# A change to a kernel

A Trainium2 kernel in Tile for eight cores. Each change is traced through the code before it is run; then its result is given, and at the end why.

## The inputs

From the reference program:

~~~python
D_MODEL = 2048
BATCH = 1
SEQ = 512
DEPTH = 1
D_SSD = D_MODEL // 2
D_ATT = D_MODEL // 4
D_SC = D_MODEL // 4
D_MIX = D_SSD + D_ATT + D_SC
SSD_HEAD_DIM = 64
SSD_HEADS = D_SSD // SSD_HEAD_DIM
SSD_GROUPS = 2
SSD_HEADS_PER_GROUP = SSD_HEADS // SSD_GROUPS
SSD_STATE = 128
SSD_CONV = 4
SSD_CHUNK = 128
SSD_CONV_DIM = D_SSD + 2 * SSD_GROUPS * SSD_STATE
ATT_HEAD_DIM = 64
ATT_HEADS = D_ATT // ATT_HEAD_DIM
IDX_HEADS = 8
IDX_DIM = 64
TOPK_MAX = 256
Q_BLOCK = 128
REL_BUCKETS = 32
REL_MAX_DIST = 128
SC_GROUPS = 8
SC_CONV = 3
D_FF = 5632
FFN_CONV = 3
NORM_EPS = 1e-6
IN_SIZES = (D_SSD, SSD_CONV_DIM, SSD_HEADS,
            D_ATT, D_ATT, D_ATT,
            IDX_HEADS * IDX_DIM, IDX_DIM, IDX_HEADS,
            D_SC, D_SC, D_SC)
D_IN_PROJ = (D_SSD + SSD_CONV_DIM + SSD_HEADS + 3 * D_ATT
             + IDX_HEADS * IDX_DIM + IDX_DIM + IDX_HEADS + 3 * D_SC)
kernel_name = "hybrid_ssd_dsa_shortconv_block"
~~~

The reference program's inputs, by name, type and shape, before any split over the cores:

~~~text
x: bfloat16 [1, 512, 2048]
norm_mix: bfloat16 [1, 2048]
w_in: bfloat16 [1, 2048, 6232]
ssd_conv_w: bfloat16 [1, 4, 1536]
ssd_conv_b: bfloat16 [1, 1536]
ssd_dt_bias: bfloat16 [1, 16]
ssd_a_log: bfloat16 [1, 16]
ssd_d: bfloat16 [1, 16]
ssd_norm: bfloat16 [1, 1024]
att_q_norm: bfloat16 [1, 64]
att_k_norm: bfloat16 [1, 64]
rel_bias: bfloat16 [32, 8]
sc_conv_w: bfloat16 [1, 3, 512]
w_out: bfloat16 [1, 2048, 2048]
norm_ffn: bfloat16 [1, 2048]
ffn_w_gate: bfloat16 [1, 2048, 5632]
ffn_w_up: bfloat16 [1, 2048, 5632]
ffn_conv_w: bfloat16 [1, 3, 5632]
ffn_w_down: bfloat16 [1, 5632, 2048]
~~~

## The kernel

This version passes the check below. Parts that the changes do not touch are left out, as marked.

~~~python
import contextlib
import math
import ml_dtypes
import numpy as np
import concourse.bass as bass
import concourse.tile as tile
from concourse import mybir
BF = mybir.dt.bfloat16
F32 = mybir.dt.float32
ACTF = mybir.ActivationFunctionType
ALU = mybir.AluOpType
AX = mybir.AxisListType
# ... lines 13 to 16 left out
O_Z, O_XS, O_B, O_C, O_DT = 0, 1024, 2048, 2304, 2560
O_Q, O_K, O_V, O_QI, O_KI, O_W = 2576, 3088, 3600, 4112, 4624, 4688
O_SB, O_SC, O_SH = 4696, 5208, 5720
# ... lines 20 to 26 left out
        "sc_conv_w": (None, None, ALL),
        "w_out": (None, None, ALL),
        "norm_ffn": (None, ALL),
        "ffn_w_gate": (None, None, ALL),
        "ffn_w_up": (None, None, ALL),
        "ffn_conv_w": (None, None, ALL),
        "ffn_w_down": (None, None, ALL),
    }
def _bucket(n):
    n = np.maximum(n, 0)
    large = 16 + (
        np.log(np.maximum(n, 16).astype(np.float32) / np.float32(16)) / np.float32(math.log(8.0)) * np.float32(16)
    ).astype(np.int32)
    return np.where(n < 16, n, np.minimum(large, 31))
def _bf(a):
    return np.ascontiguousarray(a, dtype=np.float32).astype(ml_dtypes.bfloat16)
def _constants(nc):
    c = {}
    p = np.arange(128)
    wide = np.zeros((128, 1200), np.float32)
    wide[:, 0:128] = np.eye(128)
    wide[:, 176:304] = (p[:, None] <= p[None, :])
    wide[:, 304:432] = (p[:, None] // 64 == p[None, :] // 64) / 64.0
    wide[:, 432:560] = 1.0
    wide[:96, 128:176] = (np.arange(96)[:, None] % 48 == np.arange(48)[None, :])
    wide[:, 560:688] = np.eye(128)[::-1]
    wide[:, 688:816] = np.eye(128) * NEG
    wide[0:4, 816:944] = 1.0 / 512
    wide[4:8, 944:1072] = 1.0 / 512
    wide[0:8, 1072:1200] = 1.0 / 2048
    c["bfc"] = nc.inline_tensor(_bf(wide), name="c_bf")
    m2 = np.zeros((128, 129), np.float32)
# ... lines 59 to 72 stand in the diff
    c["onehot"] = nc.inline_tensor(_bf(oh), name="c_onehot")
    m = np.zeros((8, 48, 512), np.float32)
    for core in range(8):
        for b in range(3):
            for i in range(16):
                q = 128 * (b + 1) + 16 * core + i
                m[core, b * 16 + i, q + 1:] = NEG
    c["cmask"] = nc.inline_tensor(_bf(m.reshape(8 * 48, 512)), name="c_cmask")
    return c
def kernel(tc, ins, outs):
    nc = tc.nc
    con = _constants(nc)
# ... lines 85 to 90 stand in the diff
    psum = stack.enter_context(tc.psum_pool(name="psum", bufs=1))
    x = ins["x"][0]
    win = ins["w_in"][0].rearrange("(k p) c -> p k c", p=128)
    info = {
        False: mybir.DependencyInfo(mybir.DependencyClass.NoSync, mybir.DependencyReason.DATA),
        True: mybir.DependencyInfo(mybir.DependencyClass.Sync, mybir.DependencyReason.DATA),
    }
    def after(later, *earlier, sync=False):
        for e in earlier:
            tc.add_manual_dep(later.ins, e.ins.name, info[sync], reason="order")
        return later
    dma = nc.sync.dma_start
    bulk = []
    def load(out, in_, gate=None):
        d = dma(out=out, in_=in_)
        if len(bulk) >= 3:
            after(d, bulk[-3], sync=True)
        if gate is not None:
            after(d, gate, sync=True)
        bulk.append(d)
# ... lines 111 to 118 stand in the diff
    smf2 = P.tile([128, 20], F32, name="smf2")
    x1g = P.tile([128, 2, 8, 512], BF, name="x1g")
    ss2r = P.tile([8, 2, 512], BF, name="ss2r")
    wg = P.tile([128, 16, 640], BF, name="wg")
    wu = P.tile([128, 16, 640], BF, name="wu")
    w5 = P.tile([128, 16, 128], BF, name="w5")
    wo = P.tile([128, 16, 256], BF, name="wo")
    x1T = P.tile([128, 2, 512], BF, name="x1T")
    ident, trib, blk, ones, dup48, flip, negI = (
        bfc[:, 0:128], bfc[:, 176:304], bfc[:, 304:432], bfc[:, 432:560], bfc[0:96, 128:176],
        bfc[:, 560:688], bfc[:, 688:816])
    epsc = m2c[:, 128:129]
    trif = f32c[:, 0:128]
    stack.enter_context(tc.manual_schedule(engines={mybir.EngineType.PE, mybir.EngineType.SP, mybir.EngineType.Pool, mybir.EngineType.Activation}))
    phase1 = contextlib.ExitStack()
    A = phase1.enter_context(tc.sbuf_pool(name="phase1", bufs=1))
    scratch = phase1.enter_context(tc.tile_pool(name="dram", bufs=1, space=bass.MemoryType.DRAM))
    NB = {"acc": 4, "s": 2, "t": 2}
    def bank(tag, shape, dt=F32):
        return psum.tile(shape, dt, tag=tag, bufs=NB[tag], name="ps_" + tag)
    def f2k(shape, name):
        return A.tile(shape, F32, name=name, tag="f2k", bufs=5)
    pre0 = S.preload_act_table_set("natural_log_exp_and_others")
    G.memset(sm[:], 0.0)
    sc = A.tile([128, 256], F32, name="sc")
    sf = A.tile([128, 256], F32, name="sf")
    thr = A.tile([128, 1], F32, name="thr")
    cnt = A.tile([128, 1], F32, name="cnt")
    for a, v in ((sc, NEG), (sf, NEG), (thr, 0.0), (cnt, 0.0)):
        G.memset(a[:], v)
# ... lines 149 to 156 stand in the diff
    ssr = A.tile([128, 8, 4], F32, name="ssr")
    m2r = A.tile([128, 8, 512], BF, name="m2r")
    def e4k(shape, dt, name):
        return A.tile(shape, dt, name=name, tag="e4k", bufs=3)
    xg = e4k([128, 2, 1024], BF, "xg")
    xo, gB = xg[:, 0], xg[:, 1]
# ... lines 163 to 179 stand in the diff
    sem = list(cc.sems)
# ... lines 181 to 230 stand in the diff
        (alog[:], ins["ssd_a_log"][0:1, :].to_broadcast([128, 2])),
        (sm[:, 4:8], scv[bass.ds(1024 + grp * 128, 128), :]),
        (sm[:, 8:12], scv[bass.ds(1280 + grp * 128, 128), :]),
    ]
    for s_ in range(4):
# ... lines 236 to 245 stand in the diff
    dma(out=sm[64:128, 17:18], in_=ins["att_k_norm"].rearrange("o d -> d o"))
    for h in range(2):
        dma(out=sm[64 * h:64 * h + 64, 15:16], in_=ins["ssd_d"][0:1, h:h + 1].to_broadcast([64, 1]))
    dma(out=sm[:, 16:17], in_=ins["ssd_norm"].rearrange("o c -> c o"))
    dma(out=relb[:], in_=ins["rel_bias"][:, :])
    dma(out=onehot[:], in_=con["onehot"][:, :])
    wC = wload("wC", [(O_Q + pid * 64, 64), (O_K + pid * 64, 64)])
    wS = wload("wS", [(O_SB + pid * 64, 64), (O_SC + pid * 64, 64)])
    xc = A.tile([128, 4, 256], BF, name="xc")
    load(xc[:], x[:, bass.ds(pid * 256, 256)].rearrange("(b p) c -> p b c", p=128))
    dma(out=sm2[:, 0:2], in_=ins["norm_ffn"][0].rearrange("(t p) -> p t", p=128))
    fv = ins["ffn_conv_w"][0].rearrange("t c -> c t")
    for i in range(3):
        dma(out=sm2[:, 2 + i:17 + i:3], in_=fv[0:640, i].rearrange("(j p) -> p j", p=128))
    dma(out=sm2[0:64, 17:20], in_=fv[640:704, :])
    wout = ins["w_out"][0]
    for hf in range(2):
# ... lines 263 to 353 stand in the diff
    vt = A.tile([128, 4, 64], BF, name="vt")
    S.copy(vt[:], tv[:])
    best = A.tile([128, 128], F32, name="best")
    for r in range(16):
        bs = best[0:112, 8 * r:8 * r + 8]
        V.max(bs, sc[0:112, :])
        if r < 15:
            V.match_replace(sc[0:112, :], bs, sc[0:112, :], -3e38)
    bB = A.tile([48, 128], F32, name="bB")
    V.tensor_copy(bB[:], best[64:112, :])
    mm_ = A.tile([48, 128], F32, name="mm_")
    V.tensor_tensor(mm_[:], best[0:48, :], bB[:, ::-1], ALU.max)
    V.tensor_reduce(thr[0:48], mm_[:], AX.X, ALU.min)
    V.tensor_copy(thr[64:112], thr[0:48])
    eq = A.tile([112, 256], BF, name="eq")
    ecnt = A.tile([112, 1], F32, name="ecnt")
    pre = A.tile([112, 256], F32, name="pre")
    mk = A.tile([112, 256], BF, name="mk")
    V.tensor_scalar(mm_[:], mm_[:], thr[0:48], 0.0, ALU.is_equal, ALU.add, accum_out=cnt[0:48])
    V.tensor_scalar(eq[:], sf[0:112], thr[0:112], 0.0, ALU.is_equal, ALU.add, accum_out=ecnt[:])
    V.tensor_tensor(cnt[64:112], cnt[0:48], ecnt[0:48], ALU.subtract)
# ... lines 375 to 406 stand in the diff
    gd = scratch.tile([1, 640], BF, name="gd")
# ... lines 408 to 417 stand in the diff
        T.matmul(cbp[:, c, :], lhsT=BT[:, ts], rhs=CT[:, ts], start=True, stop=True)
    cbm = A.tile([128, 4, 128], BF, name="cbm")
    tx = bank("t", [128, 4, 128], BF)
    for c in range(4):
        T.transpose(tx[:, c, :], XT[:, 128 * c:128 * c + 128], ident)
    xdt = A.tile([128, 8, 64], BF, name="xdt")
    for c in range(4):
        for h in range(2):
            S.activation(xdt[:, 2 * c + h, :], tx[:, c, 64 * h:64 * h + 64], ACTF.Copy, scale=dt[:, c, h:h + 1])
    tb = bank("t", [128, 4, 128], BF)
    for c in range(3):
        T.transpose(tb[:, c, :], BT[:, 128 * c:128 * c + 128], ident)
    Bt = A.tile([128, 3, 128], BF, name="Bt")
    S.copy(Bt[:], tb[:, 0:3, :])
    S.copy(cbm[:], cbp[:])
    gw = ins["ffn_w_gate"][0].rearrange("(k p) c -> p k c", p=128)
# ... lines 434 to 447 stand in the diff
    for h in range(2):
# ... lines 449 to 459 stand in the diff
    hst = A.tile([128, 3, 128], F32, name="hst")
    hbf = A.tile([128, 3, 128], BF, name="hbf")
    V.tensor_copy(hst[:, 0, :], stp[:, 0, :])
    for c in (1, 2):
        for h in range(2):
# ... lines 465 to 473 stand in the diff
        hs = slice(64 * h, 64 * h + 64)
        for c in range(4):
            ts = slice(128 * c, 128 * c + 128)
# ... lines 477 to 485 stand in the diff
    yf = f2k([128, 512], "yf")
    V.scalar_tensor_tensor(yf[:], XT[:], smf[:, 15:16], yps[:], ALU.mult, ALU.add)
    V.tensor_tensor(yf[:], yf[:], zs[:], ALU.mult)
    ysq = A.tile([128, 512], BF, name="ysq")
# ... lines 490 to 513 stand in the diff
        lps[b] = bank("acc", [128, 512])
        T.matmul(lps[b][:, :nk], lhsT=qn[:, 128 * b:128 * b + 128], rhs=kn[:, :nk], start=True, stop=False)
        T.matmul(lps[b][:, :nk], lhsT=flip, rhs=Tz[:, 384 - 128 * b:512], start=False, stop=(b == 0))
        if b:
            T.matmul(lps[b][:, :nk], lhsT=negI, rhs=mkr[:, b - 1, :nk], start=False, stop=True)
    pes, sums, nms = [], [], []
    for b in range(4):
        nk = 128 * (b + 1)
        nm = A.tile([128, 1], F32, name=f"nm{b}")
        nms.append(V.tensor_reduce(nm[:], lps[b][:, :nk], AX.X, ALU.max, negate=True))
        pe = f2k([128, 512], "pe")
        sm_ = A.tile([128, 1], F32, name=f"sm{b}")
        S.activation(pe[:, :nk], lps[b][:, :nk], ACTF.Exp, bias=nm[:], accum_out=sm_[:])
        pes.append(pe)
        sums.append(sm_)
    pts, vlast = {}, [nms[1]]
    def order(i):
        after(i, vlast[0])
        vlast[0] = i
        return i
    def pbar(b):
        nk = 128 * (b + 1)
        order(V.reciprocal(sums[b][:], sums[b][:]))
        pb = A.tile([128, 512], BF, name=f"pb{b % 2}")
        order(V.tensor_scalar(pb[:, :nk], pes[b][:, :nk], sums[b][:], None, ALU.mult))
        return pb
    def transp(b, pb, cp=None):
        tp = bank("t", [128, 4, 128], BF)
        for c in range(b + 1):
            T.transpose(tp[:, c, :], pb[:, 128 * c:128 * c + 128], ident)
        pts[b] = A.tile([128, 4, 128], BF, name=f"pt{b % 2}")
        if b < 2:
            order(V.tensor_copy(pts[b][:, 0:b + 1, :], tp[:, 0:b + 1, :]))
        else:
            S.copy(pts[b][:, 0:b + 1, :], tp[:, 0:b + 1, :])
    def pv(b):
        for c in range(b + 1):
            T.matmul(ops_[:, 128 * b:128 * b + 128], lhsT=vt[:, c, :], rhs=pts[b][:, c, :], start=(c == 0), stop=(c == b))
    def put(th):
        ts = slice(256 * th, 256 * th + 256)
        S.copy(m2[0:64, ts], ops_[:, ts])
        send(7 + th, m2r[:, :, ts], m2[:, ts], repeat="R p f -> S p R f")
# ... lines 556 to 559 left out
    def yb(b, gs):
        if b not in ybs:
            ybs[b] = bank("acc", [128, 2, 256])
        for g in gs:
            for k in range(4 * g, 4 * g + 4):
                T.matmul(ybs[b][:, g, :], lhsT=ysr[:, k, 128 * b:128 * b + 128], rhs=wo[:, k, :], start=(k == 4 * g), stop=(k == 4 * g + 3))
    def ycomb(b):
        t = f2k([128, 256], "t")
        S.activation(t[:], ybs[b][:, 0, :], ACTF.Copy, scale=rg[:, 0, b:b + 1])
        order(V.scalar_tensor_tensor(comb[:, b, :], ybs[b][:, 1, :], rg[:, 1, b:b + 1], t[:], ALU.mult, ALU.add))
# ... lines 570 to 575 left out
    scc = bank("s", [128, 512])
    for i, d in enumerate((0, 1, 2)):
        T.matmul(scc[64:128, d:512], lhsT=diag[64:128, 14 - d, 64:128], rhs=scm[64:128, 0:512 - d], start=(i == 0), stop=(i == 2))
    order(V.tensor_reduce(ssg[:], ssr[:].rearrange("p (g r) b -> p g b r", g=2), AX.X, ALU.add))
    pb2 = pbar(2)
    ops_ = bank("s", [64, 512])
    pv(0)
    pv(1)
    order(V.tensor_tensor(m2[64:128, :], scc[64:128], sbs[64:128], ALU.mult))
# ... lines 585 to 593 left out
    S.activation(rg[:], ssg[:], ACTF.Ln, bias=epsc, scale=1.0 / 512)
    S.activation(rg[:], rg[:], ACTF.Exp, scale=-0.5)
# ... lines 596 to 602 left out
    x1oq = e4k([128, 2, 2, 512], BF, "x1oq")
    x1o, x1q = x1oq[:, 0], x1oq[:, 1]
    accs = {}
    def oproj(th):
        ts = slice(256 * th, 256 * th + 256)
        for ct in range(2):
            cs = slice(128 * ct, 128 * ct + 128)
            acc = bank("acc", [128, 256])
            for k in range(8, 16):
                T.matmul(acc[:], lhsT=wo[:, k, cs], rhs=m2r[:, k - 8, ts], start=(k == 8), stop=(k == 15))
                if k == 8 or k == 14:
                    for b in range(2):
                        T.matmul(acc[:, 128 * b:128 * b + 128], lhsT=(xc if k == 8 else comb)[:, 2 * th + b, cs], rhs=ident, start=False, stop=False)
            V.tensor_scalar(x1o[:, ct, ts], acc[:], smf2[:, ct:ct + 1], None, ALU.mult)
            send(9 + 2 * th + ct, x1g[:, ct, :, ts], x1o[:, ct, ts], wait=False, repeat="R p f -> S p R f")
            S.activation(x1q[:, ct, ts], acc[:], ACTF.Square)
            S.copy(x1T[:, ct, ts], acc[:])
    oproj(0)
    oproj(1)
    def mm(acc, w, ct, th=None):
        ts = slice(0, 512) if th is None else slice(256 * th, 256 * th + 256)
        for r in range(8):
            T.matmul(acc[:, ts], lhsT=w(2 * r + ct), rhs=x1g[:, ct, r, ts], start=(ct == 0 and r == 0), stop=(ct == 1 and r == 7))
    def wsel(w, j):
        return lambda k: w[:, k, 128 * j:128 * j + 128]
    def arrived(th, ct):
        cc.wait_inc(sem[9 + 2 * th + ct], 16, acquire=[x1g[:, ct, :, 256 * th:256 * th + 256]])
    acc01 = {j: (bank("acc", [128, 512]), bank("acc", [128, 512])) for j in range(2)}
# ... lines 631 to 634 left out
    s2p = bank("s", [1, 512])
    for ct in range(2):
        T.matmul(s2p[:], lhsT=ones[:, 0:1], rhs=x1q[:, ct, :], start=(ct == 0), stop=(ct == 1))
    s2 = A.tile([1, 2, 512], BF, name="s2", tag="f2k", bufs=5)
    S.copy(s2[:, 0, :], s2p[:])
    s2i = V.tensor_tensor(s2[:, 1, :], s2p[:], s2[:, 0, :], ALU.subtract)
    send(13, ss2r[:].rearrange("r a f -> r (a f)"), s2[:].rearrange("p a f -> p (a f)"), wait=False, repeat="R p f -> S (R p) f")
    for hf in range(4):
        ks = slice(4 * hf, 4 * hf + 4)
        load(wg[:, ks, 256:640], gw[:, ks, 256:640], gate=s2i)
        load(wu[:, ks, 256:640], uw[:, ks, 256:640], gate=s2i)
    for hf in range(2):
        ks = slice(8 * hf, 8 * hf + 8)
        load(w5[:, ks, 0:64], gw[:, ks, 640:704])
        load(w5[:, ks, 64:128], uw[:, ks, 640:704])
    for th, ct in ((0, 1), (1, 0), (1, 1)):
        arrived(th, ct)
    cc.wait_inc(sem[13], 16, acquire=[ss2r[:]])
    cstack.close()
    phase1.close()
    B = stack.enter_context(tc.sbuf_pool(name="phase2", bufs=1, reuse_waits="tile"))
    wd = B.tile([128, 44, 256], BF, name="wd")
    wdma = lambda out, in_: after(dma(out=out, in_=in_), s2i, sync=True)
    wdv = ins["ffn_w_down"][0].rearrange("(r c) n -> c r n", r=8)
    for j in range(5):
        wdma(out=wd[:, 8 * j:8 * j + 8, :], in_=wdv[128 * j:128 * j + 128, :, :])
    wd5 = ins["ffn_w_down"][0].rearrange("(r c) n -> r c n", r=8)
# ... lines 662 to 666 left out
    cc = stack.enter_context(tc.collective(
        replica_groups=GROUPS, shared_outs=[a[:] for a in actr] + [f[:] for f in F], sems=10))
    sem = list(cc.sems)
    gpads = [B.tile([128, 514], BF, name=f"gpad{i}") for i in range(2)]
    for gpad in gpads:
        G.memset(gpad[:, 0:2], 0.0)
    r2 = B.tile([128, 512], F32, name="r2")
    def gate_up(js):
        acc, todo = {}, []
        for j in js:
            if j < 2:
                acc[j] = acc01[j]
            elif j < 5:
                acc[j] = (bank("acc", [128, 512]), bank("acc", [128, 512]))
                todo += [(acc[j][0], wsel(wg, j)), (acc[j][1], wsel(wu, j))]
            else:
                acc[j] = (bank("acc", [128, 512]),)
                todo += [(acc[j][0], wsel(w5, 0))]
        if js[0] == 0:
            todo = todo01
            for th in range(2):
                for ct in range(2):
                    if th == 0 and ct == 0:
                        continue
                    if th and ct:
                        r2p = bank("s", [128, 512])
                        for a in range(2):
                            T.matmul(r2p[:], lhsT=bfc[0:8, 1072:1200], rhs=ss2r[:, a, :], start=(a == 0), stop=(a == 1))
                        S.activation(r2[:], r2p[:], ACTF.Ln, bias=epsc)
                        S.activation(r2[:], r2[:], ACTF.Exp, scale=-0.5)
# ... lines 697 to 702 left out
        for j in js:
            n = 128 if j < 5 else 64
            gps = acc[j][0][0:n]
            ups = acc[j][1][0:n] if j < 5 else acc[j][0][64:128]
            gpad = gpads[j % 2]
            V.tensor_tensor(gpad[0:n, 2:514], gps, r2[0:n], ALU.mult)
            ga = B.tile([128, 512], F32, name=f"ga{j % 2}")
            fc = smf2[:, 2 + 3 * j:5 + 3 * j]
            V.tensor_scalar(ga[0:n], gpad[0:n, 0:512], fc[0:n, 0:1], None, ALU.mult)
            for i in (1, 2):
                V.scalar_tensor_tensor(ga[0:n], gpad[0:n, i:i + 512], fc[0:n, i:i + 1], ga[0:n], ALU.mult, ALU.add)
            gs = B.tile([128, 512], BF, name=f"gs{j % 2}")
            S.activation(gs[0:n], ga[0:n], ACTF.Silu)
            us = B.tile([128, 512], BF, name=f"us{j % 2}")
            V.tensor_tensor(us[0:n], ups, r2[128 - n:128], ALU.mult)
            ac = B.tile([128, 512], BF, name=f"ac{j % 3}")
            V.tensor_tensor(ac[0:n], us[0:n], gs[0:n], ALU.mult)
            if j < 5:
                cc.remote_dma_broadcast_einops(actr[j][:], ac[:], remote_sem=sem[j], repeat="R p f -> S p R f")
            else:
                cc.remote_dma_broadcast_einops(actr[j][:], ac[0:64], remote_sem=sem[j], repeat="R (s i) f -> S (R i) s f", sizes={"s": 4, "i": 16})
# ... lines 724 to 726 left out
    for j in range(6):
        cc.wait_inc(sem[j], 16, acquire=[actr[j][:]])
    op = [bank("s" if b < 2 else "t", [128, 256]) for b in range(4)]
    out = outs[0][0]
    def down(b, js):
        bs = slice(128 * b, 128 * b + 128)
        for j in js:
            for r in range(8 if j < 5 else 4):
                T.matmul(op[b][:], lhsT=actr[j][:, r, bs], rhs=wd[:, 8 * j + r, :], start=(j == 0 and r == 0), stop=(j == 5 and r == 3))
                if j == 0 and r == 0:
                    for ct in range(2):
                        T.matmul(op[b][:, 128 * ct:128 * ct + 128], lhsT=x1T[:, ct, bs], rhs=ident, start=False, stop=False)
        if js[-1] == 5:
            fb = B.tile([128, 256], BF, name=f"fb{b}")
            (V.tensor_copy if b % 2 else S.copy)(fb[:], op[b][:])
            cc.remote_dma_broadcast_einops(F[b][:], fb[:], remote_sem=sem[6 + b], repeat="R p f -> S p R f")
# ... lines 743 to 748 left out
    for b in range(4):
        cc.wait_inc(sem[6 + b], 16, acquire=[F[b][:]])
        dma(out=out[128 * b:128 * b + 128, :].rearrange("p (r c) -> p r c", r=8), in_=F[b][:])
    stack.close()
~~~

## The check

Each version is built for the chip and then run in the instruction-level simulator with its race detector on. The run must end, and the outputs must be finite and agree with the reference within bounds. A version can fail by a data race, a semaphore race, a deadlock, NaN or inf, wrong values, a read of memory that it has not written, or a refusal by the build. The simulator fills memory that was never written with NaN and refuses most reads of bytes that still belong to an earlier tile. Tile gives a tile its slot at its first write; tiles of one tag take their slots in the order in which the code first writes them, while other ready work may be reordered; a deadlock over slots is found when the kernel is built. The race detector takes semaphore waits and drains, with what follows from them, as order. Queue order serves between TensorE's matmuls and transposes, except in the row-tile case below; on another engine it does not order a compute instruction's write after an earlier compute instruction's read, whatever the distance. It also counts as data races, when nothing orders them, two engines on one PSUM bank and 32-partition quadrant, reads included; two matmuls from different row tiles of one tiling mode into one bank and quadrant; and two Pool instructions in which different Q7 cores both read or both write the same 16 partitions, the cores being counted from each operand's start partition. A wait on an engine's compute instruction covers its earlier compute instructions. Most reads of SBUF or PSUM bytes last written under another tensor's name are refused, padding included.

## Change 1, to the kernel above

~~~diff
--- before.py
+++ after.py
@@ -59,14 +59,21 @@
     m2[:, 0:128] = (p[:, None] % 64 == p[None, :] % 64)
     m2[:, 128] = EPS
     c["m2"] = nc.inline_tensor(m2, name="c_m2")
-    f = np.zeros((128, 136), np.float32)
+    f = np.zeros((128, 144), np.float32)
     f[:, 0:128] = (p[:, None] <= p[None, :])
     for r in range(96):
         for h in range(8):
             f[r, 128 + h] = float(h % 2 == r // 48)
+    for r in range(96):
+        for h in range(2):
+            for b in range(4):
+                f[r, 136 + 4 * h + b] = float(r % 32 == 2 * b + h)
     c["f32c"] = nc.inline_tensor(f, name="c_f32")
-    f = np.eye(10, dtype=np.float32)
-    c["gm"] = nc.inline_tensor(f, name="c_gm")
+    f = np.zeros((8, 16, 2), np.float32)
+    for core in range(8):
+        for h in range(2):
+            f[core, 2 * core + h, h] = 1.0
+    c["sel"] = nc.inline_tensor(f.reshape(128, 2), name="c_sel")
     oh = np.zeros((32, 512), np.float32)
     dist = 511 - np.arange(512)
     oh[_bucket(dist), np.arange(512)] = 1.0
@@ -85,6 +92,7 @@
     pid = nc.sync.partition_id()
     grp = pid // 4
     grp_pe = nc.tensor.partition_id() // 4
+    pid_v = nc.vector.partition_id()
     V, S, G, T = nc.vector, nc.scalar, nc.gpsimd, nc.tensor
     stack = contextlib.ExitStack()
     P = stack.enter_context(tc.sbuf_pool(name="persist", bufs=1))
@@ -111,8 +119,8 @@
         return d
     bfc = P.tile([128, 1200], BF, name="bfc")
     m2c = P.tile([128, 129], F32, name="m2c")
-    f32c = P.tile([128, 136], F32, name="f32c")
-    gmc = P.tile([10, 10], F32, name="gmc")
+    f32c = P.tile([128, 144], F32, name="f32c")
+    sel = P.tile([16, 2], F32, name="sel")
     sm = P.tile([128, 21], BF, name="sm")
     smf = P.tile([128, 21], F32, name="smf")
     sm2 = P.tile([128, 20], BF, name="sm2")
@@ -149,8 +157,12 @@
     grow = A.tile([1, 640], BF, name="grow")
     G.memset(grow[:], NEG)
     G.memset(sm2[:], 0.0)
-    hT = A.tile([128, 2, 8, 512], BF, name="hT")
-    qir = A.tile([72, 8, 48], BF, name="qir")
+    da3 = A.tile([128, 3, 32], F32, name="da3")
+    G.memset(da3[:], 0.0)
+    hT = A.tile([128, 4, 8, 256], BF, name="hT")
+    qir = A.tile([64, 8, 48], BF, name="qir")
+    kir = A.tile([72, 8, 64], BF, name="kir")
+    dtr = A.tile([16, 8, 64], F32, name="dtr")
     bcr = A.tile([128, 4, 512], BF, name="bcr")
     mkr = A.tile([128, 3, 512], BF, name="mkr")
     ysr = A.tile([128, 8, 512], BF, name="ysr")
@@ -163,17 +175,17 @@
     sh = e4k([128, 2, 1024], BF, "sh")
     sq, hh = sh[:, 0], sh[:, 1]
     for h in range(2):
-        dma(out=xo[64 * h:64 * h + 64].rearrange("t (q c) -> t q c", q=2),
-            in_=x[bass.ds(pid * 64, 64), :].rearrange("t (q h c) -> t h q c", q=2, h=2)[:, h])
+        dma(out=xo[64 * h:64 * h + 64].rearrange("t (q c) -> t q c", q=4),
+            in_=x[bass.ds(pid * 64, 64), :].rearrange("t (q h c) -> t h q c", q=4, h=2)[:, h])
     dma(out=m2c[:], in_=con["m2"][:, :])
     for h in range(2):
-        dma(out=gB[64 * h:64 * h + 64].rearrange("t (q c) -> t q c", q=2),
-            in_=ins["norm_mix"][0:1, :].rearrange("o (q h c) -> o h q c", q=2, h=2)[:, h].to_broadcast([64, 2, 512]))
+        dma(out=gB[64 * h:64 * h + 64].rearrange("t (q c) -> t q c", q=4),
+            in_=ins["norm_mix"][0:1, :].rearrange("o (q h c) -> o h q c", q=4, h=2)[:, h].to_broadcast([64, 4, 256]))
     dma(out=bfc[:, 0:176], in_=con["bfc"][:, 0:176])
     cc = tc.collective(
         replica_groups=GROUPS,
-        shared_outs=[hT[:], qir[:], bcr[:], mkr[:], ysr[:], ssr[:], m2r[:], x1g[:], ss2r[:]],
-        sems=14,
+        shared_outs=[hT[:], qir[:], kir[:], dtr[:], bcr[:], mkr[:], ysr[:], ssr[:], m2r[:], x1g[:], ss2r[:]],
+        sems=18,
     )
     cstack = contextlib.ExitStack()
     cc = cstack.enter_context(cc)
@@ -181,50 +193,57 @@
     def send(n, out, in_, wait=True, acquire=None, **kw):
         cc.remote_dma_broadcast_einops(out, in_, remote_sem=sem[n], **kw)
         if wait:
-            cc.wait_inc(sem[n], 16, acquire=[acquire if acquire is not None else out])
-    def wload(name, cols, gate=None):
+            arrive(n, acquire if acquire is not None else out)
+    def arrive(n, acquire):
+        cc.wait_inc(sem[n], 16, acquire=[acquire])
+    def wload(name, cols, gate=None, parts=1):
         w = A.tile([128, 16, sum(n for _, n in cols)], BF, name=name, tag="w", bufs=3)
-        o = 0
-        for off, n in cols:
-            load(w[:, :, o:o + n], win[:, :, off if isinstance(off, slice) else bass.ds(off, n)], gate=gate)
-            o += n
+        st = 16 // parts
+        for i in range(parts):
+            ks = slice(st * i, st * i + st)
+            o = 0
+            for off, n in cols:
+                load(w[:, ks, o:o + n], win[:, ks, off if isinstance(off, slice) else bass.ds(off, n)], gate=gate)
+                o += n
         return w
-    wQ = wload("wQ", [(O_QI + pid * 64, 64), (slice(O_W, O_W + 8), 8), (O_DT + pid * 2, 2)])
-    sx = A.tile([128, 1], F32, name="sx")
-    S.activation(sq, xo, ACTF.Square, accum_out=sx[:])
+    wQ = wload("wQ", [(O_QI + pid * 64, 64), (O_V + pid * 64, 64)])
+    sx = A.tile([128, 2], F32, name="sx")
+    S.activation(sq[:, 0:512], xo[:, 0:512], ACTF.Square, accum_out=sx[:, 0:1])
+    V.scalar_tensor_tensor(sq[:, 512:1024], xo[:, 512:1024], 1.0, xo[:, 512:1024], ALU.mult, ALU.mult, accum_out=sx[:, 1:2])
     pss = bank("s", [128, 1])
-    T.matmul(pss[:], lhsT=m2c[:, 0:128], rhs=sx[:], start=True, stop=True)
+    for i in range(2):
+        T.matmul(pss[:], lhsT=m2c[:, 0:128], rhs=sx[:, i:i + 1], start=(i == 0), stop=(i == 1))
     rst = A.tile([128, 1], F32, name="rst")
     S.activation(rst[:], pss[:], ACTF.Ln, bias=epsc, scale=1.0 / 2048)
     S.activation(rst[:], rst[:], ACTF.Exp, scale=-0.5)
-    hS = A.tile([128, 2, 8, 64], BF, name="hS")
-    for q in range(2):
-        cs = slice(512 * q, 512 * q + 512)
+    hS = A.tile([128, 4, 4, 64], BF, name="hS")
+    for q in range(4):
+        cs = slice(256 * q, 256 * q + 256)
         V.scalar_tensor_tensor(hh[:, cs], xo[:, cs], rst[:], gB[:, cs], ALU.mult, ALU.mult)
-        tph = bank("t", [128, 4, 128], BF)
-        for j in range(4):
-            T.transpose(tph[:, j, :], hh[:, 512 * q + 128 * j:512 * q + 128 * j + 128], ident)
+        tph = bank("t", [128, 2, 128], BF)
+        for j in range(2):
+            T.transpose(tph[:, j, :], hh[:, 256 * q + 128 * j:256 * q + 128 * j + 128], ident)
         hv = hS[:, q].rearrange("p (h j) t -> p h j t", h=2)
         cp = [(V.tensor_copy if h else S.copy)(hv[:, h], tph[:, :, 64 * h:64 * h + 64]) for h in range(2)]
-        send(q, hT[:, q], hS[:, q].rearrange("p k t -> p (k t)"), repeat="R p f -> S p R f")
+        send((0, 1, 16, 17)[q], hT[:, q], hS[:, q].rearrange("p k t -> p (k t)"), wait=False, repeat="R p f -> S p R f")
+    for q in range(4):
+        arrive((0, 1, 16, 17)[q], hT[:, q])
     gate = cp[1]
-    wA = A.tile([128, 16, 128], BF, name="wA", tag="w", bufs=3)
-    for q in range(2):
-        for o, c in ((0, O_KI), (64, O_V + pid * 64)):
-            load(wA[:, 8 * q:8 * q + 8, o:o + 64], win[:, 8 * q:8 * q + 8, bass.ds(c, 64)], gate=gate)
+    wK = wload("wK", [(slice(O_KI, O_KI + 72), 72)], gate=gate)
     relb = A.tile([32, 1], BF, name="relb")
     onehot = A.tile([32, 512], BF, name="onehot")
     cmask = A.tile([48, 512], BF, name="cmask")
     dtb = A.tile([128, 2], BF, name="dtb")
     alog = A.tile([128, 2], BF, name="alog")
-    sdma = nc.scalar.dma_start
     scv = ins["ssd_conv_w"][0].rearrange("t c -> c t")
     sbv = ins["ssd_conv_b"].rearrange("o c -> c o")
+    wX = wload("wX", [(O_XS + pid * 128, 128)], parts=2)
+    wT = A.tile([128, 16, 16], BF, name="wT")
+    load(wT[:], win[:, :, O_DT:O_DT + 16])
     dma(out=f32c[:], in_=con["f32c"][:, :])
-    wX = A.tile([128, 16, 128], BF, name="wX", tag="w", bufs=3)
-    for q in range(2):
-        load(wX[:, 8 * q:8 * q + 8, :], win[:, 8 * q:8 * q + 8, bass.ds(O_XS + pid * 128, 128)])
-        dma(out=(cmask, gmc)[q][:], in_=(con["cmask"][bass.ds(pid * 48, 48), :], con["gm"][:, :])[q])
+    dma(out=cmask[:], in_=con["cmask"][bass.ds(pid * 48, 48), :])
+    dma(out=sel[:], in_=con["sel"][bass.ds(pid * 16, 16), :])
+    dma(out=sm[:, 0:4], in_=scv[bass.ds(pid * 128, 128), :])
     wD = A.tile([128, 16, 128], BF, name="wD", tag="w", bufs=3)
     mid_loads = [
         (dtb[:], ins["ssd_dt_bias"][0:1, :].to_broadcast([128, 2])),
@@ -236,10 +255,9 @@
         load(wD[:, :, 16 * s_:16 * s_ + 16], win[:, :, bass.ds(O_B + 128 * s_ + pid * 16, 16)])
         dma(out=mid_loads[s_][0], in_=mid_loads[s_][1])
     load(wD[:, :, 64:128], win[:, :, bass.ds(O_SH + pid * 64, 64)])
-    dma(out=sm[:, 0:4], in_=scv[bass.ds(pid * 128, 128), :])
+    dma(out=bfc[:, 176:1200], in_=con["bfc"][:, 176:1200])
     dma(out=sm[64:128, 18:21], in_=ins["sc_conv_w"][0].rearrange("t c -> c t"))
-    dma(out=bfc[:, 176:1200], in_=con["bfc"][:, 176:1200])
-    wZ = wload("wZ", [(O_Z + pid * 128, 128)])
+    wZ = wload("wZ", [(O_Z + pid * 128, 128)], parts=2)
     for j, off in ((1, 1024 + grp * 128), (2, 1280 + grp * 128), (0, pid * 128)):
         dma(out=sm[:, 12 + j:13 + j], in_=sbv[bass.ds(off, 128), :])
     dma(out=sm[0:64, 17:18], in_=ins["att_q_norm"].rearrange("o d -> d o"))
@@ -263,91 +281,137 @@
         load(wo[:, 4 * hf:4 * hf + 4, :], wout[512 * hf:512 * hf + 512, :].rearrange("(k p) c -> p k c", p=128))
     load(wo[0:64, 8:16, :], wout[1024:1536, :].rearrange("(k p) c -> p k c", p=64))
     load(wo[64:128, 8:16, :], wout[1536:2048, :].rearrange("(k p) c -> p k c", p=64))
+    def hk(k):
+        return hT[:, k // 4, :, 64 * (k % 4):64 * (k % 4) + 64]
     def proj(w, m, acc=None, ks=(0, 16)):
         if acc is None:
             acc = bank("acc", [128, 512])
         for k in range(*ks):
-            T.matmul(acc[:m], lhsT=w[:, k, :], rhs=hT[:, k // 8, :, 64 * (k % 8):64 * (k % 8) + 64], start=(k == 0), stop=(k == 15))
+            T.matmul(acc[:m], lhsT=w[:, k, :], rhs=hk(k), start=(k == 0), stop=(k == 15))
         return acc
-    own = lambda a: a.rearrange("p (b s i) -> p b s i", b=4, s=8)[:, 1:4]
-    ownd = lambda a: a.rearrange("p s (b i) -> p b s i", b=3)
-    accQ = proj(wQ, 74)
-    aS = A.tile([72, 8, 48], BF, name="aS")
-    wdt = f2k([10, 512], "wdt")
-    V.tensor_copy(ownd(aS[64:72]), own(accQ[64:72]))
-    aSq = S.copy(ownd(aS[0:64]), own(accQ[0:64]))
-    send(2, qir[:], aS[:], rearrange="R p S f -> S p R f")
-    V.tensor_copy(wdt[:], accQ[64:74])
-    accA = proj(wA, 128)
-    kix = A.tile([64, 512], BF, name="kix")
-    S.copy(kix[:], accA[0:64])
-    def warm(n):
-        pad = bank("acc", [128, 512])
-        for i in range(n):
-            T.matmul(pad[:], lhsT=wA[:, i, :], rhs=hT[:, 0, :, 64 * i:64 * i + 64], start=(i == 0), stop=(i == n - 1))
+    accQ = proj(wQ, 128)
+    aS = A.tile([64, 8, 48], BF, name="aS")
+    S.copy(aS[:].rearrange("p s (b i) -> p b s i", b=3), accQ[0:64].rearrange("p (b s i) -> p b s i", b=4, s=8)[:, 1:4])
+    send(2, qir[:], aS[:], wait=False, rearrange="R p S f -> S p R f")
+    kps = bank("s", [72, 64])
+    for k in range(16):
+        T.matmul(kps[:], lhsT=wK[:, k, :], rhs=hS[:, k // 4, k % 4, :], start=(k == 0), stop=(k == 15))
+    kS = A.tile([72, 64], BF, name="kS")
+    S.copy(kS[:], kps[:])
+    send(14, kir[:], kS[:], wait=False, repeat="R p f -> S p R f")
+    arrive(2, qir[:])
+    arrive(14, kir[:])
+    accX = proj(wX, 128, ks=(0, 8))
+    dtp = bank("s", [16, 64])
+    for k in range(16):
+        T.matmul(dtp[:], lhsT=wT[:, k, :], rhs=hS[:, k // 4, k % 4, :], start=(k == 0), stop=(k == 15))
+    dS = A.tile([16, 64], F32, name="dS")
+    S.copy(dS[:], dtp[:])
+    send(15, dtr[:], dS[:], repeat="R p f -> S p R f")
+    vT = A.tile([128, 512], BF, name="vT")
+    V.tensor_copy(vT[64:128, :], accQ[64:128])
     w2 = A.tile([72, 2, 48], BF, name="w2")
-    V.tensor_copy(w2[64:72], qir[64:72, 0:1, :].to_broadcast([8, 2, 48]))
-    wps = bank("s", [96, 8])
-    T.matmul(wps[:], lhsT=w2[64:72].rearrange("p d t -> p (d t)"), rhs=ident[64:72, 64:72], start=True, stop=True)
+    ownw = kir[64:72].rearrange("p r t -> p (r t)").rearrange("p (b s i) -> p b s i", b=4, s=8)[:, 1:4, bass.ds(pid_v, 1), :]
+    for d in range(2):
+        V.tensor_copy(w2[64:72, d].rearrange("p (b o i) -> p b o i", b=3, o=1), ownw)
     w8 = A.tile([96, 4, 2], F32, name="w8")
-    V.tensor_tensor(w8[:].rearrange("p j e -> p (j e)"), wps[:], f32c[0:96, 128:136], ALU.mult)
     wse = A.tile([96, 4], F32, name="wse")
-    V.tensor_reduce(wse[:], w8[:], AX.X, ALU.add)
     lw = A.tile([96, 4, 48], BF, name="lw")
-    V.tensor_tensor(lw[:], dup48[:, None, :].to_broadcast([96, 4, 48]), wse[:, :, None].to_broadcast([96, 4, 48]), ALU.mult)
-    warm(4)
+    kix = kir[0:64].rearrange("p r t -> p (r t)")
     rel = e4k([96, 4, 512], BF, "rel")
     for j in range(4):
         rp = bank("s" if j % 2 else "t", [96, 512])
-        T.matmul(rp[:], lhsT=qir[0:64, 2 * j:2 * j + 2, :].rearrange("p a t -> p (a t)"), rhs=kix[:], start=True, stop=True)
+        T.matmul(rp[:], lhsT=qir[:, 2 * j:2 * j + 2, :].rearrange("p a t -> p (a t)"), rhs=kix, start=True, stop=True)
         if j == 3:
-            rel3 = V.tensor_scalar(rel[:, j, :], rp[:], 0.0, None, ALU.max)
+            V.tensor_scalar(rel[:, j, :], rp[:], 0.0, None, ALU.max)
         else:
             S.activation(rel[:, j, :], rp[:], ACTF.Relu)
-    dps = bank("s", [128, 4, 10])
+        if j == 1:
+            wps = bank("s", [96, 8])
+            T.matmul(wps[:], lhsT=w2[64:72].rearrange("p d t -> p (d t)"), rhs=ident[64:72, 64:72], start=True, stop=True)
+            V.tensor_tensor(w8[:].rearrange("p j e -> p (j e)"), wps[:], f32c[0:96, 128:136], ALU.mult)
+            V.tensor_reduce(wse[:], w8[:], AX.X, ALU.add)
+            V.tensor_tensor(lw[:], dup48[:, None, :].to_broadcast([96, 4, 48]), wse[:, :, None].to_broadcast([96, 4, 48]), ALU.mult)
+    diag = A.tile([128, 15, 128], BF, name="diag")
+    def mkdiag(o, so, n):
+        G.tensor_tensor(diag[:, o:o + n, :], ident[:, None, :].to_broadcast([128, n, 128]), sm[:, so:so + n, None].to_broadcast([128, n, 128]), ALU.mult)
+    mkdiag(0, 0, 4)
+    proj(wX, 128, accX, (8, 16))
+    scp = bank("acc", [48, 512])
+    T.matmul(scp[:], lhsT=ident[0:48, 0:48], rhs=cmask[:], start=True, stop=False)
+    for j in range(4):
+        T.matmul(scp[:], lhsT=lw[:, j, :], rhs=rel[:, j, :], start=False, stop=(j == 3))
+    dps = bank("s", [128, 4, 2])
     for b in range(4):
-        T.transpose(dps[:, b, :], wdt[:, 128 * b:128 * b + 128], gmc[:])
+        T.matmul(dps[:, b, :], lhsT=dtr[0:16, 2 * b:2 * b + 2, :].rearrange("p r t -> p (r t)"), rhs=sel[:], start=True, stop=True)
+    for a in (sc, sf):
+        for h in range(2):
+            (V.tensor_copy if a is sc and h == 0 else S.copy)(a[64 * h:64 * h + 48, :], scp[:, 256 * h:256 * h + 256])
     dt = A.tile([128, 4, 2], F32, name="dt")
     t1 = A.tile([128, 4, 2], F32, name="t1")
     acol = A.tile([128, 2], F32, name="acol")
-    V.tensor_tensor(dt[:], dps[:, :, 8:10], dtb[:, None, :].to_broadcast([128, 4, 2]), ALU.add)
+    V.tensor_tensor(dt[:], dps[:], dtb[:, None, :].to_broadcast([128, 4, 2]), ALU.add)
     V.scalar_tensor_tensor(t1[:], dt[:], -1.0, dt[:], ALU.mult, ALU.min)
     S.activation(t1[:], t1[:], ACTF.Exp)
     S.activation(t1[:], t1[:], ACTF.Ln, bias=1.0)
     V.scalar_tensor_tensor(dt[:], dt[:], 0.0, t1[:], ALU.max, ALU.add)
     S.activation(acol[:], alog[:], ACTF.Exp)
+    xpre = A.tile([128, 512], BF, name="xpre")
+    S.copy(xpre[:], accX[:])
     da = A.tile([128, 4, 2], F32, name="da")
     V.scalar_tensor_tensor(da[:], dt[:], -1.0, acol[:, None, :].to_broadcast([128, 4, 2]), ALU.mult, ALU.mult)
-    dab = e4k([128, 8, 128], F32, "dab")
-    dabi = G.tensor_copy(dab[:], da[:].rearrange("p c h -> p (c h)")[:, :, None].to_broadcast([128, 8, 128]))
-    scp = bank("acc", [48, 512])
-    T.matmul(scp[:], lhsT=ident[0:48, 0:48], rhs=cmask[:], start=True, stop=False)
-    for j in range(4):
-        T.matmul(scp[:], lhsT=lw[:, j, :], rhs=rel[:, j, :], start=False, stop=(j == 3))
-    for a in (sc, sf):
-        for h in range(2):
-            (V.tensor_copy if a is sc and h == 0 else S.copy)(a[64 * h:64 * h + 48, :], scp[:, 256 * h:256 * h + 256])
-    vT = A.tile([128, 512], BF, name="vT")
-    after(V.tensor_copy(vT[64:128, :], accA[64:128]), rel3)
-    accX = proj(wX, 128)
-    xpre = A.tile([128, 512], BF, name="xpre")
-    S.copy(xpre[:], accX[:])
+    G.tensor_copy(da3[:, :, 0:8], da[:].rearrange("p c h -> p (c h)")[:, None, :].to_broadcast([128, 3, 8]))
+    def conv_mm(j, src):
+        acc = bank("acc", [128, 512])
+        for i, d in enumerate((0, 1, 2, 3)):
+            T.matmul(acc[:, d:512], lhsT=diag[:, 4 * j + 3 - d, :], rhs=src(512 - d), start=(i == 0), stop=(i == 3))
+        return acc
+    def conv_silu(j, acc, name):
+        o = A.tile([128, 512], BF, name=name)
+        S.activation(o[:], acc[:], ACTF.Silu, bias=smf[:, 12 + j:13 + j])
+        return o
+    acvX = conv_mm(0, lambda n: xpre[:, 0:n])
     aps = bank("s", [128, 4, 2])
     T.matmul(aps[:].rearrange("p c h -> p (c h)"), lhsT=trif, rhs=da[:].rearrange("p c h -> p (c h)"), start=True, stop=True)
+    arow = bank("s", [96, 128])
+    T.matmul(arow[:], lhsT=da3[:].rearrange("p a b -> p (a b)"), rhs=trif, start=True, stop=True)
     acs = A.tile([128, 4, 2], F32, name="acs")
-    V.tensor_copy(acs[:], aps[:])
-    diag = A.tile([128, 15, 128], BF, name="diag")
-    G.tensor_tensor(diag[:, 0:12, :], ident[:, None, :].to_broadcast([128, 12, 128]), sm[:, 0:12, None].to_broadcast([128, 12, 128]), ALU.mult)
-    G.tensor_tensor(diag[:, 12:15, :], ident[:, None, :].to_broadcast([128, 3, 128]), sm[:, 18:21, None].to_broadcast([128, 3, 128]), ALU.mult)
+    S.copy(acs[:], aps[:])
+    rowf = A.tile([96, 128], F32, name="rowf")
+    S.copy(rowf[:], arow[:])
+    rs = A.tile([96, 128], BF, name="rs")
+    G.tensor_copy(rs[:], rowf[:])
+    G.tensor_tensor(rowf[0:64], rowf[0:64], rs[0:64], ALU.subtract)
+    G.tensor_copy(rs[0:64], rowf[0:64])
+    G.tensor_tensor(rowf[0:32], rowf[0:32], rs[0:32], ALU.subtract)
+    G.tensor_copy(rs[0:32], rowf[0:32])
+    Rb = e4k([96, 8, 128], BF, "Rb")
+    G.tensor_tensor(Rb[:], rs[:, None, :].to_broadcast([96, 8, 128]), f32c[0:96, 136:144, None].to_broadcast([96, 8, 128]), ALU.mult)
+    mkdiag(4, 4, 8)
     accD = proj(wD, 128)
+    Eh = A.tile([128, 2, 512], BF, name="Eh")
+    Lh = A.tile([128, 2, 512], BF, name="Lh")
+    ecol = A.tile([128, 2, 4], F32, name="ecol")
+    def decay(h):
+        ab = bank("s", [128, 512])
+        T.matmul(ab[:], lhsT=ones[0:96], rhs=Rb[:, 4 * h:4 * h + 4, :].rearrange("p c l -> p (c l)"), start=True, stop=True)
+        S.activation(Eh[:, h, :], ab[:], ACTF.Exp)
+        sg = f2k([128, 512], "sg")
+        for c in range(4):
+            S.activation(sg[:, 128 * c:128 * c + 128], ab[:, 128 * c:128 * c + 128], ACTF.Relu, bias=acs[:, c, h:h + 1], scale=-1.0)
+        S.activation(Lh[:, h, :], sg[:], ACTF.Exp, scale=-1.0)
     bcs = A.tile([64, 512], BF, name="bcs")
     S.copy(bcs[:], accD[0:64])
-    send(3, bcr[:], bcs[:], repeat="R (s i) f -> S (R i) s f", sizes={"s": 4, "i": 16})
+    send(3, bcr[:], bcs[:], wait=False, repeat="R (s i) f -> S (R i) s f", sizes={"s": 4, "i": 16})
+    decay(0)
+    decay(1)
     shs = A.tile([128, 512], BF, name="shs")
     S.copy(shs[64:128], accD[64:128])
     G.tensor_copy(smf[:], sm[:])
     qkf = A.tile([64, 1], F32, name="qkf")
     G.tensor_scalar(qkf[:], smf[0:64, 17:18], 0.125, None, ALU.mult)
+    mkdiag(12, 18, 3)
+    arrive(3, bcr[:])
     tv = bank("t", [128, 4, 64], BF)
     for c in range(4):
         T.transpose(tv[:, c, :], vT[64:128, 128 * c:128 * c + 128], ident[64:128, 64:128])
@@ -375,32 +439,9 @@
     V.tensor_tensor_scan(pre[:], eq[:], eq[:], 0.0, ALU.add, ALU.max)
     V.scalar_tensor_tensor(eq[:], pre[:], cnt[0:112], eq[:], ALU.is_le, ALU.mult)
     V.scalar_tensor_tensor(mk[:], sf[0:112], thr[0:112], eq[:], ALU.is_le, ALU.subtract)
-    Eh = A.tile([128, 2, 512], BF, name="Eh")
-    Lh = A.tile([128, 2, 512], BF, name="Lh")
-    for h in range(2):
-        ab = bank("s", [128, 512])
-        for c in range(4):
-            T.matmul(ab[:, 128 * c:128 * c + 128], lhsT=dab[:, 2 * c + h, :], rhs=trif, start=True, stop=True)
-        S.activation(Eh[:, h, :], ab[:], ACTF.Exp)
-        sg = f2k([128, 512], "sg")
-        for c in range(4):
-            S.activation(sg[:, 128 * c:128 * c + 128], ab[:, 128 * c:128 * c + 128], ACTF.Relu, bias=acs[:, c, h:h + 1], scale=-1.0)
-        S.activation(Lh[:, h, :], sg[:], ACTF.Exp, scale=-1.0)
-    ecol = A.tile([128, 2, 4], F32, name="ecol")
     G.tensor_copy(ecol[:], Eh[:].rearrange("p h (c l) -> p h c l", c=4)[:, :, :, 127])
     for h in range(2):
         G.tensor_tensor(Lh[:, h, :].rearrange("p (c l) -> p c l", c=4), Lh[:, h, :].rearrange("p (c l) -> p c l", c=4), trib[:, None, :].to_broadcast([128, 4, 128]), ALU.mult)
-    def conv_silu(j, src, name):
-        acc = bank("acc", [128, 512])
-        for i, d in enumerate((0, 1, 2, 3)):
-            T.matmul(acc[:, d:512], lhsT=diag[:, 4 * j + 3 - d, :], rhs=src(512 - d), start=(i == 0), stop=(i == 3))
-        o = A.tile([128, 512], BF, name=name)
-        S.activation(o[:], acc[:], ACTF.Silu, bias=smf[:, 12 + j:13 + j])
-        return o
-    XT = conv_silu(0, lambda n: xpre[:, 0:n], "XT")
-    bsrc = lambda s0: (lambda n: bcr[:, bass.ds(grp_pe + s0, 1), 0:n].rearrange("p s t -> p (s t)"))
-    BT = conv_silu(1, bsrc(0), "BT")
-    CT = conv_silu(2, bsrc(2), "CT")
     rps = bank("s", [1, 512])
     T.matmul(rps[:], lhsT=relb[:], rhs=onehot[:], start=True, stop=True)
     S.copy(grow[:, 0:512], rps[:])
@@ -408,10 +449,20 @@
     nc.gpsimd.dma_start(out=gd[:], in_=grow[:])
     Tz = A.tile([128, 512], BF, name="Tz")
     gda = gd[:]
+    accZ = proj(wZ, 128)
+    XT = conv_silu(0, acvX, "XT")
+    bsrc = lambda s0: (lambda n: bcr[:, bass.ds(grp_pe + s0, 1), 0:n].rearrange("p s t -> p (s t)"))
+    acvB = conv_mm(1, bsrc(0))
+    BT = conv_silu(1, acvB, "BT")
+    acvC = conv_mm(2, bsrc(2))
+    CT = conv_silu(2, acvC, "CT")
+    zs = A.tile([128, 512], BF, name="zs")
+    S.activation(zs[:], accZ[:], ACTF.Silu)
+    S.preload_act_table_set("natural_log_exp_and_others")
     for h in range(2):
         G.tensor_tensor(Eh[:, h, :], CT[:], Eh[:, h, :], ALU.mult)
     Ch = Eh
-    accZ = proj(wZ, 128)
+    accC = proj(wC, 128, ks=(0, 8))
     cbp = bank("acc", [128, 4, 128])
     for c in range(4):
         ts = slice(128 * c, 128 * c + 128)
@@ -434,14 +485,13 @@
     uw = ins["ffn_w_up"][0].rearrange("(k p) c -> p k c", p=128)
     for hf in range(2):
         ks = slice(8 * hf, 8 * hf + 8)
+        if hf == 0:
+            dma(out=Tz[:], in_=bass.AP(gda.tensor, gda.offset, [[1, 128], [1, 512]]))
         load(wg[:, ks, 0:256], gw[:, ks, 0:256])
         load(wu[:, ks, 0:256], uw[:, ks, 0:256])
-        if hf == 0:
-            dma(out=Tz[:], in_=bass.AP(gda.tensor, gda.offset, [[1, 128], [1, 512]]))
-    zs = A.tile([128, 512], BF, name="zs")
-    S.activation(zs[:], accZ[:], ACTF.Silu)
-    S.preload_act_table_set("natural_log_exp_and_others")
-    accC = proj(wC, 128, ks=(0, 8))
+    proj(wC, 128, accC, (8, 16))
+    qsq = A.tile([128, 512], BF, name="qsq")
+    S.activation(qsq[:], accC[:], ACTF.Square)
     xdd = A.tile([128, 4, 2, 64], BF, name="xdd")
     Lv = Lh[:].rearrange("p h (c l) -> p h c l", c=4)
     Gh = A.tile([128, 2, 512], BF, name="Gh")
@@ -449,11 +499,8 @@
         V.tensor_tensor(xdd[:, :, h, :], xdt[:].rearrange("p (c h) d -> p c h d", h=2)[:, :, h, :], Lv[:, h, :, 127:128].to_broadcast([128, 4, 64]), ALU.mult)
     for h in range(2):
         V.tensor_tensor(Gh[:, h, :], cbm[:].rearrange("p c l -> p (c l)"), Lh[:, h, :], ALU.mult)
-    for h in range(2):
-        ks = slice(256 * h, 256 * h + 256)
-        cc.remote_dma_broadcast_einops(mkr[:, :, ks], mk[64 * h:64 * h + 48, :], remote_sem=sem[4], repeat="R (b i) f -> S (R i) b f", sizes={"b": 3, "i": 16})
-    cc.wait_inc(sem[4], 32, acquire=[mkr[:]])
     G.tensor_copy(smf2[:], sm2[:])
+    accS = proj(wS, 128, ks=(0, 4))
     stp = bank("s", [128, 3, 128])
     for c in range(3):
         T.matmul(stp[:, c, :], lhsT=Bt[:, c, :], rhs=xdd[:, c].rearrange("p h d -> p (h d)"), start=True, stop=True)
@@ -465,9 +512,9 @@
             hs = slice(64 * h, 64 * h + 64)
             V.scalar_tensor_tensor(hst[:, c, hs], hst[:, c - 1, hs], ecol[:, h, c:c + 1], stp[:, c, hs], ALU.mult, ALU.add)
     V.tensor_copy(hbf[:], hst[:])
-    proj(wC, 128, accC, (8, 16))
-    qsq = A.tile([128, 512], BF, name="qsq")
-    S.activation(qsq[:], accC[:], ACTF.Square)
+    qps = bank("s", [128, 512])
+    T.matmul(qps[:], lhsT=blk, rhs=qsq[:], start=True, stop=True)
+    proj(wS, 128, accS, (4, 10))
     m2 = A.tile([128, 512], BF, name="m2")
     yps = bank("s", [128, 512])
     for h in range(2):
@@ -477,9 +524,6 @@
             T.matmul(yps[hs, ts], lhsT=xdt[:, 2 * c + h, :], rhs=Gh[:, h, ts], start=True, stop=(c == 0))
             if c:
                 T.matmul(yps[hs, ts], lhsT=hbf[:, c - 1, hs], rhs=Ch[:, h, ts], start=False, stop=True)
-    accS = proj(wS, 128, ks=(0, 4))
-    qps = bank("s", [128, 512])
-    T.matmul(qps[:], lhsT=blk, rhs=qsq[:], start=True, stop=True)
     qr = f2k([128, 512], "qr")
     S.activation(qr[:], qps[:], ACTF.Ln, bias=epsc)
     S.activation(qr[:], qr[:], ACTF.Exp, scale=-0.5)
@@ -490,24 +534,30 @@
     ysg = A.tile([128, 512], BF, name="ysg")
     ysgi = V.tensor_scalar(ysg[:], yf[:], smf[:, 16:17], None, ALU.mult)
     S.activation(ysq[:], yf[:], ACTF.Square)
-    send(5, ysr[:], ysg[:], repeat="R p f -> S p R f")
+    send(5, ysr[:], ysg[:], wait=False, repeat="R p f -> S p R f")
     qn = A.tile([64, 512], BF, name="qn")
     kn = A.tile([64, 512], BF, name="kn")
     after(V.scalar_tensor_tensor(qn[:], accC[0:64], qkf[:], qr[0:64], ALU.mult, ALU.mult), ysgi)
     after(V.scalar_tensor_tensor(kn[:], accC[64:128], smf[64:128, 17:18], qr[64:128], ALU.mult, ALU.mult), ysgi)
-    proj(wS, 128, accS, (4, 16))
+    proj(wS, 128, accS, (10, 16))
     sbs = A.tile([128, 512], BF, name="sbs")
     scs = A.tile([128, 512], BF, name="scs")
     scm = A.tile([128, 512], BF, name="scm")
-    S.copy(scs[64:128], accS[64:128])
-    G.tensor_tensor(scm[64:128], scs[64:128], shs[64:128], ALU.mult)
-    S.copy(sbs[64:128], accS[0:64])
     ysp = bank("s", [128, 4])
     for b in range(4):
         T.matmul(ysp[:, b:b + 1], lhsT=ysq[:, 128 * b:128 * b + 128], rhs=ones[:, 0:1], start=True, stop=True)
     yss = A.tile([128, 4], F32, name="yss")
     S.copy(yss[:], ysp[:])
-    send(6, ssr[:], yss[:], repeat="R p f -> S p R f")
+    send(6, ssr[:], yss[:], wait=False, repeat="R p f -> S p R f")
+    S.copy(scs[64:128], accS[64:128])
+    S.copy(sbs[64:128], accS[0:64])
+    for h in range(2):
+        ks = slice(256 * h, 256 * h + 256)
+        cc.remote_dma_broadcast_einops(mkr[:, :, ks], mk[64 * h:64 * h + 48, :], remote_sem=sem[4], repeat="R (b i) f -> S (R i) b f", sizes={"b": 3, "i": 16})
+    G.tensor_tensor(scm[64:128], scs[64:128], shs[64:128], ALU.mult)
+    cc.wait_inc(sem[4], 32, acquire=[mkr[:]])
+    arrive(5, ysr[:])
+    arrive(6, ssr[:])
     lps = {}
     for b in range(4):
         nk = 128 * (b + 1)
~~~

### Trace

1. Hunks in order.
 - Constants: `f32c` grows to [128,144], and `sel` [16,2] replaces `gmc`.
 - `pid_v` is added on the Vector engine.
 - New tiles are `da3`, `kir`, `dtr`. `hT` becomes [128,4,8,256] and `qir` [64,8,48].
 - Input is split in four (`q=4`). `sems` goes 14→18, and `send`/`arrive` are split.
 - `wQ` now holds QI and V. `wK` (72 columns) and `wT` (16) are new, and `wA` is gone.
 - kir/dt exchange (semaphores 14, 15); `rel`, `wps`, `scp`, `dps` are reordered; `warm` is removed.
 - Decay uses `da3`, `arow`, `rowf`, `rs`, `Rb` in place of `dab`.
 - The conv is split into `conv_mm`/`conv_silu`; `accZ`, `accC`, `accS`, `qps` move.
 - The `mkr` send moves late, and `ysr`/`ssr` waits become `arrive`.

2. Does the four-way layout keep the channel order? `xo[64h+t, 256q+c]` = x[t, 512q+256h+c]. `tph[:, j, 64h:64h+64]` goes to `hS[:, q]` entry 2h+j, so k = 4q+2h+j. First: q=0,h=0,j=0 gives k=0. Middle: q=1,h=1,j=0 gives channel 768, k=6. Last: k=15, channel 1920. `hk(k)` reads `hT[:, k//4, :, 64*(k%4)...]`, the same k.

3. Are the new semaphores distinct? `send((0, 1, 16, 17)[q]...)`, 2, 14, 15, 3, 4, 5, 6, 7–13: highest index 17, `sems=18`. Each is waited at 16, and semaphore 4 at 32 for two sends. Apart from semaphore 4, no index is used twice by different sends.

4. Who writes `kir`, `dtr` and `qir` before reads? `arrive(14, kir[:])` and `arrive(2, qir[:])` precede `ownw`, `kix` and `rp`. `send(15, dtr[:], dS[:]...)` keeps its wait ahead of `dps`. `bcr` has `arrive(3...)` before `conv_mm(1,...)`, `mkr` the 32 wait before `lps`, and `ysr`/`ssr` their `arrive` lines before the output part.

5. Index weights: O_KI+64 = 4688 = O_W, so one 72-column slice covers both. `ownw` picks token 128b+16·pid+i for b=1..3, giving [8,3,1,16]; the destination view (b=3,o=1,i=16) is the same shape. Both sit on partitions 64–71.

6. dt: `dps[:, b, :]` is a [16,128] stationary by [16,2]. `sel[2·core+h, h]` = 1 selects heads 2·core and 2·core+1. All four matmuls are single-shot on disjoint columns, so a bit clear by `start=True` loses no data. The Trainium skill's PSUM page says first_mm clears bits and leaves data alone.

7. Decay: `rs` rows 64–95 hold the bf16 head, 32–63 the first remainder, 0–31 the second. `Rb` keeps row r in block 4h+b where r%32 = 2b+h, so `ones[0:96]` sums three parts. `da3` columns 8–31 are zeroed by `G.memset(da3[:], 0.0)`. All Pool operands in this chain start at partition 0, so the cores match.

8. PSUM tag "acc" (4), in order of first write: accQ, accX, scp, acvX, accD, accZ, acvB, acvC, accC, cbp, accS, then the four lps. The inputs of the `XT` silu precede acvC on PE, and those of `qn`/`kn` and `cbm` precede the lps. No tile waits on a later PE instruction.

9. PSUM tag "s" (2): pss0, kps1, dtp0, rp1 in 1, wps0, rp3 in 1, dps0, aps1, arow0, ab 1,0, rps1, stp0, qps1, yps0, ysp1. Each earlier holder has its reader (for instance `S.copy(rowf[:], arow[:])` before ab in slot 0) issued without needing the new tile. Tag "t": four `tph`, rp0, rp2, tv, tx, tb; likewise no cycle.

10. SBUF tags: w is wQ, wK, wX, wD(wQ), wZ(wK), wC(wX), wS(wD); each predecessor's projection comes earlier on PE. f2k loses `wdt`, but pe3 still follows qr and the later reuse pairs are unchanged. e4k: `Rb` follows xg and x1oq follows sh.

11. `V.scalar_tensor_tensor(sq[:, 512:1024], ..., accum_out=sx[:, 1:2])`: output and accumulator are SBUF and the accumulator is F32. The Trainium skill does not say which operation this form's accumulator folds with, so no fault rests on it.

12. Does the space hold? Growth: da3 384, kir 1024, dtr 2048, wT 512, kS 128, dS 256, rowf 512, rs 256, minus kix 1024, gives 4096 B; `f32c` and `sel` cancel after 32-byte padding. The total has to be formed.

13. Persist, per partition: constants and small tiles 3872, x1g 16384, ss2r 2048, wg and wu 40960, w5 4096, wo 8192, x1T 2048 = 77600.

14. Phase1 tags: f2k 10240, w 12288, e4k 12288 = 34816. First group: sc/sf/thr/cnt 2112, grow 1280, da3 384, hT 16384, qir 768, kir 1024, dtr 2048, bcr 4096, mkr 3072, ysr 8192, ssr 128, m2r 8192 = 47680.

15. Remaining named tiles:
 - hS, sx, rst, relb, onehot, cmask, dtb, alog, wT 4768; xc 2048; aS to lw with kS, dS, vT 2816; diag 3840.
 - dt group 160; xpre 1024; rowf, rs 768; Eh, Lh, ecol 4128; bcs, shs, qkf 2080; vt 512; best, bB, mm_ 1536; eq, ecnt, pre, mk 2080.
 - Tz 1024; XT, BT, CT, zs 4096; cbm, xdt, Bt 2816; qsq, xdd, Gh 4096; hst, hbf 2304; m2 1024; ysq, ysg 2048; qn, kn 2048; sbs, scs, scm 3072; yss 32; nm, sm 256; pb, pt 4096.
 Sum 52672.

16. 77600+34816+47680+52672 = 212768 B. The Trainium skill's SBUF page puts usable space on trn2 at about 224−16 = 208 KiB = 212992 B, leaving 224 B. `comb[:, b, :]`, `rg` and `ssg` are used, but their allocations stand in left-out lines. `comb` spans four blocks of 256 columns and is a matmul operand beside the bf16 `xc`: 2048 B if it has its own slot. Then 212768+2048+64 = 214880, which is 1888 over. The earlier version on the same count is 210784 and fits. A shared slot for `comb` would save it; that line is not visible.

17. Weighing: indices, waits, banks and slot order close. The space sum crosses 208 KiB by 1888 B under the plain reading of `comb`, and would be met first, while pools are laid out at the build. The uncertainty lies in the unseen allocation and in the "about" on the limit. The forecast is a build refusal for lack of SBUF; if it does fit, a pass is likely.

Verdict before the run: the build refuses it (chance of passing: 42 in 100).

### Result

The version was refused by the build.

~~~text
ValueError: Not enough space for pool "phase1" with 134.0625 kb per partition, max_allocated=0 in MemoryType.SB. There was 132.0625 kb per partition left
Pool allocated at kernel.py:163
~~~

## Trying a fix

Step 16 found it: the limit is crossed. The message asks 134.0625 kb for "phase1" with 132.0625 left: 137280 against 135232 bytes, 2048 over. Full-width tiles dead before later ones start should share slots; that keeps the new exchange buffers.

~~~diff
--- before.py
+++ after.py
@@ -233,5 +233,5 @@
     relb = A.tile([32, 1], BF, name="relb")
     onehot = A.tile([32, 512], BF, name="onehot")
-    cmask = A.tile([48, 512], BF, name="cmask")
+    cmask = A.tile([48, 512], BF, name="cmask", tag="cmzs", bufs=1)
     dtb = A.tile([128, 2], BF, name="dtb")
     alog = A.tile([128, 2], BF, name="alog")
@@ -309,5 +309,5 @@
     S.copy(dS[:], dtp[:])
     send(15, dtr[:], dS[:], repeat="R p f -> S p R f")
-    vT = A.tile([128, 512], BF, name="vT")
+    vT = A.tile([128, 512], BF, name="vT", tag="vtys", bufs=1)
     V.tensor_copy(vT[64:128, :], accQ[64:128])
     w2 = A.tile([72, 2, 48], BF, name="w2")
@@ -357,5 +357,5 @@
     V.scalar_tensor_tensor(dt[:], dt[:], 0.0, t1[:], ALU.max, ALU.add)
     S.activation(acol[:], alog[:], ACTF.Exp)
-    xpre = A.tile([128, 512], BF, name="xpre")
+    xpre = A.tile([128, 512], BF, name="xpre", tag="xpqs", bufs=1)
     S.copy(xpre[:], accX[:])
     da = A.tile([128, 4, 2], F32, name="da")
@@ -457,5 +457,5 @@
     acvC = conv_mm(2, bsrc(2))
     CT = conv_silu(2, acvC, "CT")
-    zs = A.tile([128, 512], BF, name="zs")
+    zs = A.tile([128, 512], BF, name="zs", tag="cmzs", bufs=1)
     S.activation(zs[:], accZ[:], ACTF.Silu)
     S.preload_act_table_set("natural_log_exp_and_others")
@@ -491,5 +491,5 @@
         load(wu[:, ks, 0:256], uw[:, ks, 0:256])
     proj(wC, 128, accC, (8, 16))
-    qsq = A.tile([128, 512], BF, name="qsq")
+    qsq = A.tile([128, 512], BF, name="qsq", tag="xpqs", bufs=1)
     S.activation(qsq[:], accC[:], ACTF.Square)
     xdd = A.tile([128, 4, 2, 64], BF, name="xdd")
@@ -531,5 +531,5 @@
     V.scalar_tensor_tensor(yf[:], XT[:], smf[:, 15:16], yps[:], ALU.mult, ALU.add)
     V.tensor_tensor(yf[:], yf[:], zs[:], ALU.mult)
-    ysq = A.tile([128, 512], BF, name="ysq")
+    ysq = A.tile([128, 512], BF, name="ysq", tag="vtys", bufs=1)
     ysg = A.tile([128, 512], BF, name="ysg")
     ysgi = V.tensor_scalar(ysg[:], yf[:], smf[:, 16:17], None, ALU.mult)
~~~

Three shared slots save 3072 bytes, so "phase1" asks 131.0625 kb of 132.0625. The last readers of `cmask`, `xpre` and `vT` are matmuls or transposes issued before `zs`, `qsq` and `ysq` are first written, and each later tile is written whole, so no slot cycle arises. The remaining risk is a fault that the refusal hid, such as the accumulator of `scalar_tensor_tensor` or a race in the reordered exchanges. Chance of passing: 72 in 100.

The patched version passed the check.

The pass confirms that the pool now fits and that the results stay within bounds in the simulator; the patched version was not run on a chip. The patch cures the fault and keeps all of the change. The shared slots add no new order on PE's readers, since `zs`, `qsq` and `ysq` each already depend on later PE work than their slot's last reader. `vT` could equally share with `zs`. No pair was tested alone.

## Why change 1 failed

The rule comes from the build's message: a pool must fit whole in the room that the pools before it leave. A tile with its own slot costs its padded size however short its life is, and a tile on a shared tag costs nothing beyond the tag's slots. So dropping `wdt` and `dab` returned nothing. Before the change the pool asked for 133184 B, and 2048 B of slack protected it.

On a chip. The build refuses this version, so no program exists and nothing reaches a chip.

The trace in hindsight. The forecast was right, by the true cause. Step 16 decided it, with 2048 B for `comb` and 64 B for `rg` and `ssg` added to the printed tiles.

Two figures are false. Step 16's "1888 over", which step 17 repeats, is 2048 by the message, and its "leaving 224 B" is 64: the room left is 135232 B, where 212992 − 77600 gives 135392. The 160 B difference is not explained by the printed persist tiles.

Step 16 rested on left-out lines and a guess for `comb`; its phase1 share matches the request exactly, which makes separate slots for `comb`, `rg` and `ssg` likely. The room that the message states settles the doubt about the approximate limit. Step 12's 4096 B recounts correctly. The refusal hid no second fault: the patched version passed, as step 17 expected of a version that fits.

To carry over. When a change adds many single-use tiles to a nearly full SBUF pool, sum the whole pool with 32-byte padding, and credit a removed tile only if it had its own slot or if its removal makes its tag's slots smaller, since a tag's slots have the size of its largest tile.
